# A change to a kernel

A Trainium2 kernel in raw Bass. Each change is traced through the code before it is run; then its result is given, and at the end why.

## The inputs

From the reference program:

~~~python
D_MODEL = 1024
BATCH = 1
SEQ = 256
DEPTH = 2
CHUNK = 64
MEM_LEN = 256
Q_BLOCK = 128
N_MIXERS = 2
DA_HEADS = 6
DA_HEAD_DIM = 64
DA_WIDTH = DA_HEADS * 2 * DA_HEAD_DIM
HG_HEADS = 6
HG_KEY_DIM = 128
HG_VAL_DIM = 128
HG_KEY_WIDTH = HG_HEADS * HG_KEY_DIM
HG_VAL_WIDTH = HG_HEADS * HG_VAL_DIM
MEM_HEADS = 4
MEM_HEAD_DIM = 64
MEM_WIDTH = MEM_HEADS * MEM_HEAD_DIM
MIX_WIDTH = DA_WIDTH + MEM_WIDTH
D_FF_DENSE = 2816
N_EXPERTS = 8
TOP_K = 2
D_FF_EXPERT = 3584
EPS = 1e-6
MASK_VALUE = -1e30
N_A = (DEPTH + 1) // 2
N_B = DEPTH // 2
F32 = jnp.float32
RET_HEADS = 4
RET_DK = 256
RET_DV = 512
RET_CHUNK = 128
MLA_HEADS = 8
MLA_NOPE = 128
MLA_ROPE = 64
MLA_V = 128
MLA_Q_RANK = 256
MLA_KV_RANK = 256
ATTN_Q_BLOCK = 128
MOBA_HEADS = 16
MOBA_DH = D_MODEL // MOBA_HEADS
MOBA_BLOCK = 256
MOBA_TOPK = 3
MOBA_Q_CHUNK = 32
ROPE_THETA = 10000.0
LN_EPS = 1e-5
RMS_EPS = 1e-6
NEG = -1e30
DN_ALPHA = (2.0 * DEPTH) ** 0.25
DN_BETA = (8.0 * DEPTH) ** -0.25
N_ODD = DEPTH // 2
def setup_inputs(seed=0):
    out = dict(first_inputs(seed))
    for name, value in second_inputs(seed + 1).items():
        if name != "x":
            out[name + "_2"] = value
    for name, value in third_inputs(seed + 2).items():
        if name != "x":
            out[name + "_3"] = value
    return out
def setup_inputs(seed=0):
    import zlib
    import numpy as np
    out = dict(_drawn_inputs(seed))
    spreads = {}
    factors = {'a_mem_norm': 8.0,
     'b_out_norm': 3.324,
     'b_mem_norm': 8.0,
     'q_norm_even_2': 8.0,
     'kv_norm_even_2': 8.0,
     'norm_post_3': 2.958,
     'mlstm_conv_b_3': 2.692}
    for name, (base, spread) in spreads.items():
        noise = np.random.default_rng([zlib.crc32(name.encode()), seed]).standard_normal(out[name].shape)
        drawn = base * np.exp(spread * noise) if base else spread * noise
        out[name] = __import__('jax').numpy.asarray(drawn.astype(out[name].dtype))
    for name, factor in factors.items():
        out[name] = (out[name] * factor).astype(out[name].dtype)
    return out
~~~

## The kernel

This version passes the check below. Parts that the changes do not touch are left out, as marked.

~~~python
from contextlib import ExitStack, contextmanager
import numpy as np
import concourse.bass as bass
from concourse import mybir
F32 = mybir.dt.float32
F32R = mybir.dt.float32r
I32 = mybir.dt.int32
U32 = mybir.dt.uint32
ACT = mybir.ActivationFunctionType
ALU = mybir.AluOpType
AX_X = mybir.AxisListType.X
ds = bass.ds
P = 128
S = 256
TT = S // P
D = 1024
DC = D // P
SLOTS = 3
SLOT = 4096
STAGE_SEMS = (range(148, 190), range(190, 232))
NEG = -1e30
# ... lines 22 to 31 left out
    causal = np.where(t[None, :] <= t[:, None], 0.0, NEG)
# ... lines 33 to 43 left out
    for half in (64, 32, 16, 8, 4, 2, 1):
# ... lines 45 to 55 left out
    half = np.zeros((P, P))
# ... lines 57 to 72 left out
    rows, at = [], {}
    def add(key, name, offset, n):
        at[key] = sum(r[2] for r in rows)
# ... lines 76 to 92 left out
COLUMN_ROWS, COL = column_table()
N_COLS = sum(r[2] for r in COLUMN_ROWS)
class Fields:
    pass
class Order:
    def __init__(self, eng, sem):
        self.eng, self.sem, self.n = eng, sem, 0
    def __call__(self, instruction):
        instruction.then_inc(self.sem, 1)
        self.n += 1
        self.eng.wait_ge(self.sem, self.n)
class Stage:
    def __init__(self, nc, block, stack, sems):
        self.nc, self.block, self.stack, self.sems, self.n = nc, block, stack, sems, 0
    def sem(self, name):
        s = self.stack.enter_context(self.nc.semaphore(name, num=self.sems[self.n]))
        self.n += 1
        return s
@contextmanager
def stage(k, name):
    nc = k.nc
    with ExitStack() as stack:
        with nc.Block(no_gpsimd_drain=True) as block:
            if k.used_sems:
                @block.gpsimd
                def _(pool):
                    pool.sem_clear(k.used_sems)
            sems = STAGE_SEMS[k.stages % 2]
            st = Stage(nc, block, stack, sems)
            st.name = name
            yield st
        k.stages += 1
        k.used_sems = range(sems[0], sems[0] + st.n) if st.n else None
def run(kind, w, c0, src, evict, on="act", count=1, width=512, nk=DC, k0=0, acc=1, n=S, tiles=TT,
        rows=P, loads=None, bias=None, pieces=None, source=None):
    half = nk // 2
# ... lines 129 to 137 left out
    r.kind, r.src, r.evict, r.on, r.count, r.width, r.nk = kind, src, evict, on, count, width, nk
    r.acc, r.n, r.tiles, r.rows, r.loads, r.bias = acc, n, tiles, rows, loads or whole, bias
# ... lines 140 to 151 left out
    r.pieces = pieces
# ... lines 153 to 164 left out
class Stream:
    def __init__(self, k):
        self.k = k
        self.jobs = []
        self.starts = []
        self.flat = []
        self.groups = self.halves = self.pairs = 0
        self.at = 0
# ... lines 173 to 181 left out
    def place(self, r, i, j):
        m, per = Fields(), r.per_turn
        m.r, m.j, m.i = r, j, i
        m.p = i * per + j
        m.number = i * per + (r.first + j)
        m.slot = (r.first + j) % SLOTS
        m.uses = i * (per // SLOTS) + (r.first + j) // SLOTS
        group = r.group + j // r.acc
        m.bank, m.before = group % SLOTS, i + group // SLOTS
        m.halves = i * (per * r.parts) + (r.halves + j * r.parts)
        m.pairs = i * (per * (r.parts == 2)) + (r.pairs + j * (r.parts == 2))
        return m
    def load(self, sp, r, i, j):
        m = self.place(r, i, j)
        if nonzero(m.uses):
            sp.wait_ge(self.k.panel_used, m.number - (SLOTS - 1))
        for dst, src in (r.loads(m.p) if r.kind != "experts" else r.expert_loads(i + j // r.per_turn, j % r.per_turn)):
            sp.dma_start(dst(self.k.ring[:, m.slot, :]), src).then_inc(self.k.panel_loaded[m.slot], 16)
# ... lines 200 to 219 left out
    def round_weights(self, act, m, halves=(0, 1)):
        k = self.k
        for h in halves[0:m.r.parts]:
            if h == 0:
                act.wait_ge(k.panel_loaded[m.slot], (m.uses + 1) * 32)
            if h == 0 and m.r.parts == 2:
                if nonzero(m.pairs):
                    act.wait_ge(k.first_half_used, m.pairs)
            elif nonzero(m.number):
                act.wait_ge(k.panel_used, m.number)
            b = h + 2 - m.r.parts
            src = m.r.part_view(k.ring[:, m.slot, :], m.j, h)
            k.nc.scalar.activation(self.part(k.w_hi, b, m), src, ACT.Copy).then_inc(k.hi_ready, 1)
    def rest_of_weights(self, dve, m, halves=(0, 1)):
        k = self.k
        for h in halves[0:m.r.parts]:
            dve.wait_ge(k.hi_ready, m.halves + (h + 1))
            b = h + 2 - m.r.parts
            src = m.r.part_view(k.ring[:, m.slot, :], m.j, h)
            k.nc.vector.tensor_tensor(self.part(k.w_lo, b, m), src, self.part(k.w_hi, b, m).bitcast(F32),
                                      ALU.subtract).then_inc(k.lo_ready, 1)
# ... lines 241 to 243 left out
    def each(self, eng, r, body):
        trips = r.count // SLOTS if r.count >= 2 * SLOTS and r.acc == 1 and r.group >= SLOTS else 0
        if trips:
            with eng.Fori(0, trips) as i:
                for j in range(SLOTS):
                    body(self.place(r, i, j))
        for p in range(trips * SLOTS, r.count):
            body(self.place(r, 0, p))
# ... lines 252 to 257 stand in the diff
            prepare(self.place(self.jobs[self.at + 1][0], 0, 0), (0,))
    def each_with_next(self, eng, runs, prepare, body, side, evict_first=False):
# ... lines 260 to 285 left out
    def products(self, pe, m, by_chunk=False):
# ... lines 287 to 292 left out
        src = r.source(m.p)
        nk, width = r.part_shape(m.j)
        for h in range(max(r.parts, 1)):
# ... lines 296 to 303 left out
            for o in range(width // P if r.kind == "F" else r.tiles):
# ... lines 305 to 313 left out
                for c in range(nk):
                    if by_chunk and h in (0, r.by_rows) and o == 0:
                        pe.wait_ge(self.features_split, first_row + c + 1)
                    if r.pieces and m.j < 2 * r.acc and h in (0, r.by_rows) and o == 0 and (first_row + c) % 4 == 0:
                        pe.wait_ge(self.source_split, 2 * r.pieces(m.j) + min(first_row + c, 4) // 4 + 1)
# ... lines 319 to 332 left out
    def stage(self, name, side=None, extra=(), source=(), features=None, norm=False):
# ... lines 334 to 371 left out
            def _(sp):
                for dst, src in extra:
                    sp.dma_start(dst, src).then_inc(extra_loaded, 16)
                self.ahead(sp)
                if extra:
                    sp.wait_ge(extra_loaded, 16 * len(extra))
                for step in steps.get("sp", ()):
                    step()
            @st.block.tensor
            def _(pe):
                beside = steps.get("pe")
                if features:
                    for c in range(DC):
                        turn(c)
                for r in runs:
                    if not beside and not features:
                        self.each(pe, r, lambda m: self.products(pe, m))
                        continue
                    for p in range(r.count):
                        self.products(pe, self.place(r, 0, p), by_chunk=features and r is runs[0] and p == 0)
                        if not beside:
                            continue
                        for step in beside.get(r.first - runs[0].first + p + 2, ()):
                            step()
            @st.block.scalar
            def _(act):
                self.each_with_next(act, runs, lambda m, halves=(0, 1): self.round_weights(act, m, halves),
                                    lambda m: evict(act, m, "act"), steps.get("act", {}))
            @st.block.vector
            def _(dve):
                self.each_with_next(dve, runs, lambda m, halves=(0, 1): self.rest_of_weights(dve, m, halves),
                                    lambda m: evict(dve, m, "dve"), steps.get("dve", {}), evict_first=norm)
            if "pool" in steps:
                @st.block.gpsimd
                def _(pool):
                    for step in steps["pool"]:
                        step()
        self.at += 1
def to_features(dst, c0=0, func=ACT.Copy, chunks=4, bias=None, scale=1.0):
    def evict(nc, banks, p):
        flat = banks.rearrange("p b n -> p (b n)")
# ... lines 413 to 421 left out
def to_tokens(dst, f0=0, width=512):
# ... lines 423 to 427 left out
        at = x[:, :, ds(p * 512, 512)]
# ... lines 429 to 432 left out
def column(k, key, c=0):
    return k.cols[:, COL[key] + c:COL[key] + c + 1]
def features_of(k, st, banks, x, out, gain=None, shift=None):
# ... lines 436 to 438 left out
    def chunk(c):
        return k.ps[:, banks[c // 2], (c % 2) * S:(c % 2 + 1) * S]
# ... lines 441 to 485 left out
def layer_scales(k, st, halves, w_gain, w_bias, moments=True):
    nc, x = k.nc, k.x
    run_ = k.stream.jobs[k.stream.at][0]
    rows_loaded, halves_summed = st.sem("rows_loaded"), st.sem("halves_summed")
    moments_ready, root_ready, scale_ready = st.sem("moments_ready"), st.sem("root_ready"), st.sem("scale_ready")
# ... lines 491 to 527 left out
    bank = k.stream.place(run_, 0, halves[1]).bank
# ... lines 529 to 553 left out
def scales_of(k, st, eps=1e-6):
    nc = k.nc
    squares_summed, half_ready, root_ready = st.sem("squares_summed"), st.sem("half_ready"), st.sem("root_ready")
    scale_ready = st.sem("scale_ready")
# ... lines 558 to 601 left out
def normed_features(k, name, x, out, gain=None, shift=None, eps=1e-6, second=None, zeros=None):
    nc = k.nc
    with stage(k, name) as st:
        squares_summed, mean_ready = st.sem("squares_summed"), st.sem("mean_ready")
        root_ready, scaled = st.sem("root_ready"), st.sem("scaled")
        transposed, dve_order = st.sem("transposed"), st.sem("dve_order")
# ... lines 608 to 611 left out
        def chunk(c):
            return k.ps[:, c // 2, (c % 2) * S:(c % 2 + 1) * S]
        if zeros is not None:
            zeroed = st.sem("zeroed")
            @st.block.gpsimd
            def _(pool):
                nc.gpsimd.memset(zeros, 0.0).then_inc(zeroed, 1)
                pool.wait_ge(zeroed, 1)
# ... lines 620 to 667 left out
        def _(pe):
            if gain is not None:
                pe.wait_ge(scaled, TT)
            for c in range(DC):
                for t in range(TT):
                    last = nc.tensor.transpose(k.ps[:, c // 2, (c % 2) * S + t * P:(c % 2) * S + (t + 1) * P],
                                               y[:, t, c * P:(c + 1) * P], k.ident[:, :])
                if c % 2:
                    last.then_inc(transposed, 1)
def feature_norm(k, name, x, heads, per, out, tmp, eps, pieces, center=False, gain=None, one_gain=None, shift=None,
                 gate=None):
    nc = k.nc
    with stage(k, name) as st:
        ones_ready, sums_ready = st.sem("ones_ready"), st.sem("sums_ready")
        centred, squared, squares_ready = st.sem("centred"), st.sem("squared"), st.sem("squares_ready")
        root_ready, dve_order, scaled = st.sem("root_ready"), st.sem("dve_order"), st.sem("scaled")
# ... lines 684 to 700 left out
        def _(pe):
# ... lines 702 to 709 left out
            for s in range(n + 1):
                if s < n and center:
                    if s >= 2:
                        pe.wait_ge(centred, s - 1)
                    total(x, 0, s).then_inc(sums_ready, 1)
                if s >= 1:
                    pe.wait_ge(squared, s)
                    if s >= 3:
                        pe.wait_ge(root_ready, s - 2)
                    total(tmp, 4, s - 1).then_inc(squares_ready, 1)
        @st.block.scalar
        def _(act):
            for s in range(n + 1):
                if s < n:
                    if center:
                        act.wait_ge(centred, s + 1)
                    nc.scalar.activation(of(tmp, s), of(x, s), ACT.Square).then_inc(squared, 1)
                if s >= 1:
# ... lines 728 to 730 left out
                    nc.scalar.activation(root(s - 1), sums(4, s - 1), ACT.Sqrt,
                                         bias=k.eps(eps)).then_inc(root_ready, 1)
            if shift is not None:
                for p in range(n):
                    act.wait_ge(scaled, p + 1)
                    for c in range(heads * per):
                        t0, t1 = pieces[p][1]
                        last = nc.scalar.activation(tmp[:, c, t0:t1], x[:, c, t0:t1], ACT.Silu, scale=gain(c),
                                                    bias=shift(c))
                    last.then_inc(silu_ready, 1)
        @st.block.vector
        def _(dve):
            o = Order(dve, dve_order)
            def finish(p):
                (h0, h1), (t0, t1) = pieces[p]
                dve.wait_ge(root_ready, p + 1)
                o(nc.vector.reciprocal(root(p), root(p)))
                plain = gate is None and gain is None
                dst = of(out, p) if plain else of(x, p)
# ... lines 750 to 773 left out
            for s in range(n + 1):
                if s < n and center:
                    dve.wait_ge(sums_ready, s + 1)
                    nc.vector.tensor_tensor(of(x, s), of(x, s), spread(sums(0, s), s), ALU.subtract).then_inc(centred, 1)
# ... lines 778 to 780 left out
                    finish(s - 1)
            if shift is not None:
# ... lines 783 to 788 stand in the diff
    u.scores, u.values, u.scale, u.mask, u.n, u.factor, u.floor = scores, values, scale, mask, n, factor, floor
    u.causal = causal
    u.tiles = [(1, 0, S), (0, S, P)] if causal else [(0, 0, n), (1, S, n)]
    u.blocks = [(0, P, 0, 0), (1, P, P, S)] if causal else \
        [(b, min(P, n - b * P), 0, b * S) for b in range(-(-n // P))]
    u.width = S + P if causal else len(u.blocks) * S
    return u
def attention(k, name, groups, work):
    nc = k.nc
    units = []
    for g, (us, r0, dv, dst, gate) in enumerate(groups):
# ... lines 800 to 806 left out
    with stage(k, name) as st:
        scores_ready, neg_max_ready, exp_done = st.sem("scores_ready"), st.sem("neg_max_ready"), st.sem("exp_done")
        norms_ready, transposed, pt_ready = st.sem("norms_ready"), st.sem("transposed"), st.sem("pt_ready")
        values_done, out_read, dve_order = st.sem("values_done"), st.sem("out_read"), st.sem("dve_order")
# ... lines 811 to 958 left out
        f0, half = (c - gu) * 4, rows(c) // 2
# ... lines 960 to 970 left out
    r.gu, r.tiles, r.experts, r.rows = gu, tiles, experts, rows
# ... lines 972 to 974 left out
    loaded = [nc.alloc_semaphore(f"ada_loaded{i}") for i in range(3)]
    used, order = st.sem("ada_used"), st.sem("ada_order")
    rows = w["w_ada_3"].rearrange("(k p) c -> p k c", p=P)
# ... lines 978 to 999 left out
def swiglu(k, name, x, h_in, hidden, gated, raw, weight=None, extra=(), beside=None, features=None):
    nc, stream = k.nc, k.stream
# ... lines 1002 to 1013 left out
        last = isinstance(e, int) and e == r.experts - 1
# ... lines 1015 to 1024 left out
        request, add = beside(st) if beside else (None, None)
# ... lines 1026 to 1029 left out
        def _(sp):
            for dst, src in extra:
                sp.dma_start(dst, src).then_inc(extra_loaded, 16)
            stream.ahead(sp)
            if extra:
                sp.wait_ge(extra_loaded, 16 * len(extra))
        if beside:
            @st.block.gpsimd
            def _(pool):
                for i in range(24):
                    request(i)
# ... lines 1041 to 1132 left out
EXPERTS, GATE_PANELS, DOWN_PANELS = 8, 14, 7
# ... lines 1134 to 1154 left out
    half = lambda pair_: tuple(x.rearrange("p c (s n) -> p (c s) n", s=2)[:, 0:DC, :] for x in pair_)
    picked_one = (one_tile("picked_one_hi", 14336, 8), one_tile("picked_one_lo", 15360, 8))
    v.picked = {2: (k.h, picked), 1: (half(k.h), picked_one)}
    both = pair("picked_both", 14336, 16)[:, :, 0:TURNED_ROOM]
# ... lines 1159 to 1170 left out
    v.gated = a(18432, 2, 512)
# ... lines 1172 to 1176 left out
    v.chosen, v.place, v.at, v.share = (a(20864 + 16 * i, 2, 8) for i in range(4))
    v.counts, v.ranks, v.order_f = (a(20928 + 8 * i, 1, 8)[:, 0, :] for i in range(3))
def routed_experts(k, v, x, final_gain):
    nc, stream = k.nc, k.stream
# ... lines 1181 to 1224 left out
    with stage(k, "experts") as st:
        dve_order, exp_ready, exps_done = st.sem("dve_order"), st.sem("exp_ready"), st.sem("exps_done")
# ... lines 1227 to 1235 left out
        root_ready, scale_ready = st.sem("root_ready"), st.sem("scale_ready")
# ... lines 1237 to 1510 left out
        def _(dve):
# ... lines 1512 to 1578 left out
            def normalise():
                dve.wait_ge(root_ready, 1)
                nc.vector.reciprocal(k.stat[:, 2:4], k.stat[:, 2:4]).then_inc(scale_ready, 1)
                dve.wait_ge(scale_ready, 1)
# ... lines 1583 to 1600 left out
            nc.vector.tensor_tensor(v.chosen, v.chosen, second, ALU.add).then_inc(chosen_ready, 1)
# ... lines 1602 to 1610 left out
            nc.vector.tensor_copy(k.order[:, :], v.order_f).then_inc(order_ready, 1)
# ... lines 1612 to 1659 left out
def load(k, name, pairs):
    with stage(k, name) as st:
        loaded = st.sem("loaded")
        @st.block.sync
        def _(sp):
            for dst, src in pairs:
                sp.dma_start(dst, src).then_inc(loaded, 16)
            sp.wait_ge(loaded, 16 * len(pairs))
LAM_INIT = 0.8 - 0.6 * float(np.exp(-0.3 * 0))
HEADS1 = 6
MEM_HEADS = 4
def plan_block1(k, w):
# ... lines 1672 to 1678 stand in the diff
    v.dense_gated, v.dense_raw = a(15360, 2, 512), a(16384, 2, 512)
    v.q, v.fz, v.i_tok, v.g = a(4096, 6), a(5632, 2, 768), a(7168, 2, 768), a(8704, 6)
    v.log_f, v.kT, v.qm_b = v.fz, a(10240, 6), a(11776, 2)
    v.levels, v.level_masks, v.decays = a(12288, 9, P), a(13440, 8, P), a(14464, 16, P)
    v.qe, v.ke, v.attn, v.cross = a(16512, 14, P), a(18304, 14, P), a(20096, 6, P), a(0, 4, P)
    v.k_tok, v.tmp_b, v.work_b = a(14464, 2, 768), a(16000, 6), a(17536, 6)
# ... lines 1685 to 1687 left out
    v.mem_pairs = [(k.pair_part("mem_a_hi", 4096, 8), k.pair_part("mem_a_lo", 12288, 8)),
                   (k.pair_part("mem_b_hi", 14336, 8), k.pair_part("mem_b_lo", 16384, 8))]
# ... lines 1690 to 1707 left out
    s.add([run("F", wb, 0, k.h, to_features(v.q)),
# ... lines 1709 to 1714 left out
           run("F", wb, 3072, k.h, to_features(v.qm_b, chunks=2, scale=0.125), width=256)])
    s.add([run("T", w["b_w_out"], 0, v.cat_parts[1:], add_to_residual(k.x), on="dve", count=2, pieces=lambda p: 0)])
    s.add([run("T", w["moe_router"], 0, k.h, to_tokens(k.logits, width=8), width=8)])
    s.add([routed_run(w["moe_w_gate_up"], w["moe_w_down"])])
# ... lines 1719 to 1725 stand in the diff
    for name, offset, n in COLUMN_ROWS:
        done = 0
        while done < n:
            m = min(n - done, P - r % P)
            src = w[name].flatten()[offset + done * P:offset + (done + m) * P].rearrange("(n d) -> n d", d=P)
# ... lines 1731 to 1773 stand in the diff
            nc.vector.memset(v.rows[:, 4, :], 0.0).then_inc(zeroed, 1)
            o(nc.vector.memset(k.eps_cols[:, 0:1], 1e-6))
            o(nc.vector.memset(k.eps_cols[:, 1:2], 1e-5))
            o(nc.vector.memset(k.ones_row[:, :], 1.0))
            o(nc.vector.memset(k.small[:, :], 0.0))
            dve.wait_ge(lam_loaded, 64)
            for i in range(2):
# ... lines 1781 to 1795 stand in the diff
        r = 64 * (h % 2)
        u = unit([(qm[r:r + 64, h // 2, :], km[r:r + 64, h // 2, :])],
                 lambda b, h=h: vm[:, b, h * 64:(h + 1) * 64])
        groups.append(([u], r, 64, cat[r:r + 64, 6 + h // 2, :], None))
    return groups
def hgrn_gates(k, v):
    nc = k.nc
    with stage(k, "hgrn_gates") as st:
        act_order, log_ready, keys_ready = st.sem("act_order"), st.sem("log_ready"), st.sem("keys_ready")
        transposed, dve_order = st.sem("transposed"), st.sem("dve_order")
# ... lines 1806 to 1810 left out
        def _(act):
            o = Order(act, act_order)
            nc.scalar.activation(v.k_tok.rearrange("p t n -> p (t n)"), fz, ACT.Sigmoid,
                                 scale=-1.0).then_inc(keys_ready, 1)
            o(nc.scalar.activation(t1, fz, ACT.Abs))
            o(nc.scalar.activation(t1, t1, ACT.Exp, scale=-1.0))
            nc.scalar.activation(t1, t1, ACT.Ln, bias=1.0).then_inc(log_ready, 1)
        @st.block.tensor
        def _(pe):
            for i in range(24):
                last = nc.tensor.matmul(k.ps[:, 6, i:i + 1], ada_sums[:, i * P:(i + 1) * P], k.ones[:, 0:1],
                                        start=True, stop=True)
            last.then_inc(ada_summed, 1)
            pe.wait_ge(keys_ready, 1)
            for h in range(HEADS1):
                for t in range(TT):
                    last = nc.tensor.transpose(k.ps[:, h // 2, (h % 2) * S + t * P:(h % 2) * S + (t + 1) * P],
                                               v.k_tok[:, t, h * P:(h + 1) * P], k.ident[:, :])
            last.then_inc(transposed, 1)
        @st.block.vector
        def _(dve):
            o = Order(dve, ada_order)
            dve.wait_ge(ada_summed, 1)
            o(nc.vector.tensor_tensor(ada, k.ps[:, 6, 0:24], k.cols[:, COL["shift"]:COL["shift"] + 24], ALU.add))
            nc.vector.scalar_tensor_tensor(ada[:, 8:16], ada[:, 8:16], 1.0,
                                           k.cols[:, COL["norm_pre_3"]:COL["norm_pre_3"] + 8], ALU.add, ALU.mult)
            dve.wait_ge(transposed, 1)
            nc.vector.tensor_copy(v.kT.rearrange("p c n -> p (c n)"),
                                  k.ps[:, 0:3, :].rearrange("p b n -> p (b n)"))
            dve.wait_ge(log_ready, 1)
            nc.vector.scalar_tensor_tensor(v.log_f.rearrange("p t n -> p (t n)"), fz, 0.0, t1, ALU.min,
                                           ALU.subtract)
def hgrn_attention(k, v):
    nc = k.nc
    n = HEADS1 * TT
    with stage(k, "hgrn_attention") as st:
        sums_ready, exp_done, decayed = st.sem("sums_ready"), st.sem("exp_done"), st.sem("decayed")
        scores_done, attn_ready = st.sem("scores_done"), st.sem("attn_ready")
        out_ready, out_read, dve_order = st.sem("out_ready"), st.sem("out_read"), st.sem("dve_order")
# ... lines 1850 to 1853 left out
        def _(pe):
            def exponents(m):
# ... lines 1856 to 1861 left out
                last.then_inc(sums_ready, 1)
# ... lines 1863 to 1894 left out
        def _(act):
            def copy_out(h):
                act.wait_ge(out_ready, h + 1)
                nc.scalar.activation(v.cat[:, h, :], k.ps[:, 7, (h % 2) * S:(h % 2 + 1) * S], ACT.Copy).then_inc(out_read, 1)
            for m in range(n):
                act.wait_ge(sums_ready, m + 1)
                if m >= 2:
                    act.wait_ge(decayed, m - 1)
                nc.scalar.activation(v.decays[:, (m % 2) * 8:(m % 2) * 8 + 8, :].rearrange("p l t -> p (l t)"),
                                     k.ps[:, 2 * (m % 2):2 * (m % 2) + 2, :].rearrange("p b n -> p (b n)"),
                                     ACT.Exp).then_inc(exp_done, 1)
                if m % 2 and m > 2:
                    copy_out((m - 3) // 2)
            copy_out(HEADS1 - 1)
        @st.block.vector
        def _(dve):
# ... lines 1911 to 1939 left out
            for m in range(n):
                if m + 1 < n:
                    decay(m + 1)
# ... lines 1943 to 1950 stand in the diff
    s.stage("in_a", features=(k.x, k.h, lambda i: column(k, "a_norm_mix", i)))
    groups = []
    for h in range(HEADS1):
        us = []
        for m in range(2):
            r = 64 * m
            us.append(unit([(v.qk[r:r + 64, h, :], v.qk[r:r + 64, 6 + h, :])],
                           lambda b, h=h: v.v_tok[:, b, h * P:(h + 1) * P],
# ... lines 1959 to 1967 stand in the diff
           features=(k.x, k.h, lambda i: column(k, "dense_norm", i)))
    s.stage("in_b", features=(k.x, k.h, lambda i: column(k, "b_norm_mix", i)), extra=[(v.levels.rearrange("p c n -> p (c n)"), c["levels"]),
                           (v.level_masks.rearrange("p c n -> p (c n)"), c["level_masks"])])
# ... lines 1971 to 1978 stand in the diff
            side=lambda st: scaled_tokens(k, st, k.x, v.gain_row), extra=[(v.slot_numbers, c["slots"])])
    routed_experts(k, v, k.x, w["final_norm"].flatten().partition_broadcast(P))
RET_HEADS, RET_DV = 4, 512
MLA_HEADS, MLA_NOPE, MLA_ROPE, MLA_V = 8, 128, 64, 128
# ... lines 1983 to 1991 left out
def plan_block2(k, w):
# ... lines 1993 to 1995 left out
    v.squares, v.cat, v.decay = a(7168, 4), a(12288, 24), a(16384, 8)
# ... lines 1997 to 2007 left out
    def twice(p):
        src = wi[:, 6656:6720].rearrange("(k p) c -> p k c", p=P)
# ... lines 2010 to 2020 left out
    scale = (MLA_NOPE + MLA_ROPE) ** -0.5
# ... lines 2022 to 2030 left out
    s.add([run("T", None, 0, v.cat_parts[0][1:], add_to_residual(k.x, DN_ALPHA), on="dve", count=6, acc=3,
               loads=rows_of_eight(w["w_out_even_2"]), source=lambda p: v.cat_parts[p % 3][1:],
               pieces=lambda p: p % 3)])
# ... lines 2034 to 2038 left out
    s.add([run("T", w["w_out_odd_2"], 0, v.cat2_parts[1:], add_to_residual(k.x, DN_ALPHA), on="dve", count=2,
               pieces=lambda p: 0)])
    return v
def rotation_tables(k, st, w, v):
# ... lines 2043 to 2052 left out
    flat = lambda x: x.rearrange("p c n -> p (c n)")
# ... lines 2054 to 2076 left out
def rotation(k, st, pieces, partner, cos, sin, turned, first, tables_ready=None):
# ... lines 2078 to 2080 left out
    flat = [(r, p) for r in runs for p in range(r.count)]
# ... lines 2082 to 2115 left out
    pieces = [(x[:, 4 * (i % 2):4 * (i % 2) + 4, :], i) for i, x in enumerate((v.rq, v.rq, v.rk, v.rk))]
# ... lines 2117 to 2119 left out
    pieces = [(x[:, 4 * (i % 2):4 * (i % 2) + 4, :], i) for i, x in enumerate((v.q2, v.q2, v.k2, v.k2))]
# ... lines 2121 to 2123 left out
    squared, sums_ready, root_ready = st.sem("latent_squared"), st.sem("latent_sums_ready"), st.sem("latent_root_ready")
    ones_ready, order, normed = st.sem("latent_ones_ready"), st.sem("latent_order"), st.sem("latent_normed")
    ones, root = k.diag[:, 0, :], k.norm_row[:, 0:512]
# ... lines 2127 to 2146 left out
        spread = root.rearrange("p (h n) -> p h n", h=2).unsqueeze(2).broadcast_to([P, 2, 2, S])
# ... lines 2148 to 2156 left out
    ones_ready, sums_ready, centred = st.sem("ones_ready"), st.sem("sums_ready"), st.sem("centred")
    squared, squares_ready, root_ready = st.sem("squared"), st.sem("squares_ready"), st.sem("root_ready")
    order, scaled = st.sem("order"), st.sem("scaled")
# ... lines 2160 to 2210 left out
    prepare, sums, centre, squares, square_sums, roots, finish, root_ready = retention_norm(k, st, v, lat_root_ready)
# ... lines 2212 to 2266 left out
        def _(dve):
            for h in range(RET_HEADS):
                dve.wait_ge(scores_ready, h + 1)
                if h >= 2:
                    dve.wait_ge(out_ready, h - 1)
                nc.vector.tensor_tensor(v.weights[:, 2 * (h % 2):2 * (h % 2) + 2, :],
                                        k.ps[:, h % 2, :].rearrange("p (b n) -> p b n", b=2),
                                        v.decay[:, 2 * h:2 * h + 2, :], ALU.mult).then_inc(decayed, 1)
        @st.block.scalar
        def _(act):
            for h in range(RET_HEADS):
                act.wait_ge(out_ready, h + 1)
                nc.scalar.activation(v.cat[:, 4 * h:4 * h + 4, :].rearrange("p c n -> p (c n)"),
                                     k.ps[:, 4 + 2 * (h % 2):6 + 2 * (h % 2), :].rearrange("p b n -> p (b n)"),
                                     ACT.Copy).then_inc(out_read, 1)
# ... lines 2282 to 2333 left out
    def F(c0, dst, key, func=ACT.Identity, count=1, chunks=4, width=512, first=0):
        return run("F", wi, c0, k.h, to_features(dst, func=func, chunks=chunks, bias=biased(key, first)), count=count,
                   width=width)
    def T(c0, dst, row_, count=1, width=512):
# ... lines 2338 to 2558 left out
        def _(dve):
            for j in range(2):
                for g in range(NSA_GROUPS):
                    t = v.ckv[:, 2 * j + g, :].rearrange("p (n l) -> p l n", l=16)
                    pe_ = k.cols[:, COL["pe"] + 32 * j:COL["pe"] + 32 * j + 32].unsqueeze(2)
                    for half in range(2):
                        nc.vector.tensor_tensor(
                            v.blocks[:, 32 * j + 16 * half:32 * j + 16 * half + 16, g * N_CMP:(g + 1) * N_CMP],
                            t[:, :, half:half + N_CMP],
                            pe_[:, 16 * half:16 * half + 16, :].broadcast_to([P, 16, N_CMP]), ALU.add)
        @st.block.scalar
        def _(act):
            act.dma_start(v.w2, w["nsa_cmp_w2_3"].rearrange("j (k p) c -> p (j k) c", p=P)).then_inc(loaded, 16)
            nc.scalar.activation(v.g3, v.g3, ACT.Sigmoid)
            act.wait_ge(loaded, 16)
# ... lines 2574 to 2596 left out
        def _(dve):
            dve.wait_ge(turned, 1)
            nc.vector.tensor_copy(v.hidden.rearrange("p c n -> p (c n)"),
                                  k.ps[:, 2, 0:8 * N_CMP]).then_inc(hidden_ready, 1)
            dve.wait_ge(ready, 1)
            nc.vector.tensor_copy(v.kc[:, 0, :], k.ps[:, 0, 0:2 * N_CMP])
            dve.wait_ge(ready, 2)
            nc.vector.tensor_copy(v.vc[0:N_CMP, :, :].rearrange("p g n -> p (g n)"), k.ps[0:N_CMP, 1, 0:2 * P])
# ... lines 2605 to 2633 left out
def gated_end(k, st, v, out):
# ... lines 2635 to 2645 left out
    def squares(half):
# ... lines 2647 to 2649 left out
        for t in range(TT):
            nc.scalar.activation(k.ps[:, 2 * free + t, :], v.o_tok[:, t, half * 512:(half + 1) * 512], ACT.Square,
                                 accum_out=k.stat[:, 2 * half + t:2 * half + t + 1]).then_inc(squares_summed, 1)
# ... lines 2653 to 2659 left out
    def mean():
        nc.vector.wait_ge(squares_summed, 2 * TT)
        nc.vector.tensor_tensor(k.stat[:, 4:6], k.stat[:, 0:2], k.stat[:, 2:4], ALU.add).then_inc(mean_ready, 1)
    def root():
        nc.scalar.wait_ge(mean_ready, 1)
        nc.scalar.activation(k.stat[:, 6:8], k.stat[:, 4:6], ACT.Sqrt, scale=1.0 / D,
                             bias=k.eps(1e-6)).then_inc(root_ready, 1)
    def finish():
        nc.vector.wait_ge(root_ready, 1)
        nc.vector.reciprocal(k.stat[:, 6:8], k.stat[:, 6:8]).then_inc(scale_ready, 1)
        nc.vector.wait_ge(scale_ready, 1)
# ... lines 2671 to 2681 left out
def block3(k, w, c, v, out):
# ... lines 2683 to 2686 left out
    feature_norm(k, "mlstm_norm", v.ya, LSTM_HEADS, 2, v.ya, v.squares_a, 1e-5,
                 [((h, h + 1), WHOLE) for h in range(LSTM_HEADS)], center=True,
                 gain=lambda i: column(k, "mlstm_norm_3", i), gate=v.ao)
# ... lines 2690 to 2697 left out
    feature_norm(k, "conformer_norm", v.u, 1, 8, v.yb, v.squares_b, 1e-5,
                 [((0, 1), (t * P, (t + 1) * P)) for t in range(TT)], center=True,
                 gain=lambda i: column(k, "conf_ln_g_3", i), shift=lambda i: column(k, "conf_ln_b_3", i), gate=v.bz)
# ... lines 2701 to 2717 left out
def build(nc, w, c, out, parts=(1, 2, 3)):
# ... lines 2719 to 2738 left out
    k.cols, k.rows = sb("cols", [P, 640]), k.xn
    k.norm_row = k.xn.rearrange("p t n -> p (t n)")
    k.diag = sb("diag", [P, TT, P])[:, :, :]
    k.half_stats, k.moments = sb("half_stats", [P, TT, 2, 6])[:, :, :, :], sb("moments", [P, TT, 2])[:, :, :]
    k.stat, k.soft = sb("stat", [P, 8]), sb("soft", [P, 2, 8])[:, :, :]
# ... lines 2744 to 2750 stand in the diff
    k.c_cols, k.lstm = sb("c_cols", [P, 32]), sb("lstm", [P, 56])
    k.i_f, k.g3 = sb("i_f", [P, TT, 8])[:, :, :], sb("g3", [P, TT, 24])[:, :, :]
    k.ps = nc.alloc_psum_tensor("ps", [P, 8, 512], F32)
# ... lines 2754 to 2809 left out
~~~

## The check

Each version is built for the chip and then run in the instruction-level simulator with its race detector on. The run must end, and the outputs must be finite and agree with the reference within bounds. A version can fail by a data race, a semaphore race, a deadlock, NaN or inf, wrong values, a read of memory that it has not written, or a refusal by the build. The simulator fills memory that was never written with NaN and refuses most reads of bytes that still belong to an earlier tile.

## Change 1, to the kernel above

~~~diff
--- before.py
+++ after.py
@@ -252,6 +252,8 @@
     def begins_early(self, i):
         return 0 < i < len(self.jobs) and self.jobs[i][0].parts == 2 and self.jobs[i][0].kind != "routed"
     def open_stage(self, prepare):
+        if self.at == 0:
+            return
         prepare(self.place(self.jobs[self.at][0], 0, 0), (1,) if self.begins_early(self.at) else (0, 1))
     def first_of_next(self, prepare):
         if self.begins_early(self.at + 1):
@@ -783,6 +785,63 @@
                 for p in range(n):
                     dve.wait_ge(silu_ready, p + 1)
                     nc.vector.tensor_tensor(of(out, p), of(tmp, p), of(gate, p), ALU.mult)
+def head_norm(k, name, x, gain, tmp, gate=None):
+    nc = k.nc
+    rows = HEADS1 * TT
+    pick = k.norm_row[:, 0:2 * rows - 1]
+    spread = k.norm_row[0:rows, P:P + rows * P].rearrange("p (r n) -> p r n", r=rows)
+    root = k.norm_row[0:rows, P + rows * P:2 * P + rows * P]
+    flat = lambda y, p: y[:, 2 * p:2 * p + 2, :].rearrange("p h n -> p (h n)")
+    pairs = HEADS1 // 2
+    with stage(k, name) as st:
+        dve_order, pick_ready, spread_ready = st.sem("dve_order"), st.sem("pick_ready"), st.sem("spread_ready")
+        squared, sums_ready, root_ready = st.sem("squared"), st.sem("sums_ready"), st.sem("root_ready")
+        scale_ready, scale_spread, gated = st.sem("scale_ready"), st.sem("scale_spread"), st.sem("gated")
+        @st.block.scalar
+        def _(act):
+            nc.scalar.activation(k.stat[:, 0:1], k.eps(1e-6), ACT.Sqrt)
+            for p in range(pairs):
+                nc.scalar.activation(flat(tmp, p), flat(x, p), ACT.Square).then_inc(squared, 1)
+            act.wait_ge(sums_ready, 1)
+            nc.scalar.activation(root, k.ps[0:rows, 6, 0:P], ACT.Sqrt, bias=k.eps_cols[0:rows, 0:1]).then_inc(root_ready, 1)
+        @st.block.tensor
+        def _(pe):
+            pe.wait_ge(pick_ready, 1)
+            for h in range(HEADS1):
+                pe.wait_ge(squared, h // 2 + 1)
+                for t in range(TT):
+                    r = TT * h + t
+                    last = nc.tensor.matmul(k.ps[0:rows, 6, 0:P], pick[:, rows - 1 - r:2 * rows - 1 - r],
+                                            tmp[:, h, t * P:(t + 1) * P], start=(r == 0), stop=(r == rows - 1))
+            last.then_inc(sums_ready, 1)
+            pe.wait_ge(spread_ready, 1)
+            pe.wait_ge(scale_ready, 1)
+            for p in range(pairs):
+                for i in range(2 * TT):
+                    last = nc.tensor.matmul(k.ps[:, p, i * P:(i + 1) * P], spread[:, 2 * TT * p + i, :], root,
+                                            start=True, stop=True)
+                last.then_inc(scale_spread, 1)
+        @st.block.vector
+        def _(dve):
+            o = Order(dve, dve_order)
+            o(nc.vector.memset(pick, 0.0))
+            nc.vector.memset(pick[:, rows - 1:rows], 1.0 / P).then_inc(pick_ready, 1)
+            nc.vector.tensor_copy(spread, k.ident[0:rows, 0:rows].unsqueeze(2).broadcast_to([rows, rows, P])
+                                  ).then_inc(spread_ready, 1)
+            if gate is not None:
+                for p in range(pairs):
+                    dve.wait_ge(squared, p + 1)
+                    nc.vector.scalar_tensor_tensor(flat(x, p), flat(x, p), gain, flat(gate, p), ALU.mult,
+                                                   ALU.mult).then_inc(gated, 1)
+            dve.wait_ge(root_ready, 1)
+            nc.vector.reciprocal(root, root).then_inc(scale_ready, 1)
+            for p in range(pairs):
+                dve.wait_ge(scale_spread, p + 1)
+                if gate is not None:
+                    dve.wait_ge(gated, p + 1)
+                    nc.vector.tensor_tensor(flat(x, p), flat(x, p), k.ps[:, p, :], ALU.mult)
+                else:
+                    nc.vector.scalar_tensor_tensor(flat(x, p), flat(x, p), gain, k.ps[:, p, :], ALU.mult, ALU.mult)
 WHOLE = (0, S)
 def unit(scores, values, scale=1.0, mask=None, causal=False, n=S, factor=None, floor=False):
     u = Fields()
@@ -1672,7 +1731,7 @@
     a = k.area
     v = Fields()
     v.km, v.vm, v.cat = [a(0, 2), a(1024, 2)], [a(512, 2), a(1536, 2)], a(2048, 8)
-    v.mem_tok = a(6144, 2, 1024)
+    v.mem_tok, v.lam_in = a(6144, 2, 1024), a(11520, 4, 64)
     v.qk, v.v_tok, v.qm = a(4096, 12), a(7168, 2, 768), a(8704, 2)
     v.alibi, v.work, v.tmp, v.rows = a(9216, 6, S + P), a(12288, 6), a(13312, 6), a(14848, 5, P)
     v.dense_hidden = (k.pair_part("dense_hidden_hi", 4096, 22), k.pair_part("dense_hidden_lo", 9728, 22))
@@ -1719,7 +1778,7 @@
     return v
 def setup(k, w, c, v):
     nc = k.nc
-    small = [(k.ident, "ident"), (k.ones, "ones"), (k.upper, "upper"), (k.causal, "causal"),
+    small = [(k.ones, "ones"), (k.upper, "upper"), (k.causal, "causal"),
              (k.pair_rot, "pair_rot"), (k.half_rot, "half_rot"), (k.freq, "freq"), (k.cmp_mask, "cmp_mask"),
              (k.experts, "experts")]
     pieces, r = [], 0
@@ -1731,43 +1790,72 @@
             pieces.append((v.rows[r % P:r % P + m, r // P, :], src))
             r += m
             done += m
-    last_rows = N_COLS % P
-    lam = k.lam_in
+    lam = v.lam_in
+    (high_a, low_a), (high_b, low_b) = v.mem_pairs
+    gain_a, gain_b = (lambda i: column(k, "a_mem_norm", i)), (lambda i: column(k, "b_mem_norm", i))
+    first_panel = k.stream.place(k.stream.jobs[0][0], 0, 0)
     with stage(k, "setup") as st:
-        loaded, rows_loaded, lam_loaded = st.sem("loaded"), st.sem("rows_loaded"), st.sem("lam_loaded")
-        zeroed, transposed, order = st.sem("zeroed"), st.sem("transposed"), st.sem("order")
+        mem_loaded, ident_loaded, loaded = st.sem("mem_loaded"), st.sem("ident_loaded"), st.sem("loaded")
+        rows_loaded, rows_by_sp, lam_loaded = st.sem("rows_loaded"), st.sem("rows_by_sp"), st.sem("lam_loaded")
+        zeroed, order, columns_ready = st.sem("zeroed"), st.sem("order"), st.sem("columns_ready")
+        rows_turned, mem_turned = st.sem("rows_turned"), st.sem("mem_turned")
         lam_sums, lam_exps = st.sem("lam_sums"), st.sem("lam_exps")
+        mean_ready, root_ready, mem_scaled = st.sem("mean_ready"), st.sem("root_ready"), st.sem("mem_scaled")
+        mem_high = st.sem("mem_high")
         more_rows_loaded = nc.alloc_semaphore("more_rows_loaded")
+        def chunk(c):
+            return k.ps[:, c // 2, (c % 2) * S:(c % 2 + 1) * S]
         @st.block.sync
         def _(sp):
+            sp.dma_start(v.mem_tok, w["mem"].rearrange("(t p) d -> p t d", p=P)).then_inc(mem_loaded, 16)
+            sp.dma_start(k.ident[:, :], c["ident"]).then_inc(ident_loaded, 16)
+            sp.wait_ge(zeroed, 1)
+            for dst, src in pieces[2::3]:
+                sp.dma_start(dst, src).then_inc(rows_by_sp, 16)
             sp.dma_start(k.x[:, :, :], w["x"].rearrange("(t p) d -> p t d", p=P)).then_inc(loaded, 16)
-            sp.dma_start(v.mem_tok, w["mem"].rearrange("(t p) d -> p t d", p=P)).then_inc(loaded, 16)
             for dst, name in small:
                 sp.dma_start(dst[:, :], c[name]).then_inc(loaded, 16)
             k.stream.load_range(sp, 0, SLOTS)
-            sp.wait_ge(loaded, 16 * (2 + len(small)))
+            sp.wait_ge(loaded, 16 * (1 + len(small)))
         @st.block.scalar
         def _(act):
-            act.wait_ge(zeroed, 1)
-            for dst, src in pieces[0::2]:
-                act.dma_start(dst, src).then_inc(rows_loaded, 16)
             for i, name in enumerate(("a_lam_q1", "a_lam_k1", "a_lam_q2", "a_lam_k2")):
                 act.dma_start(lam[:, i, :], w[name].flatten().partition_broadcast(P)).then_inc(lam_loaded, 16)
+            act.wait_ge(zeroed, 1)
+            for dst, src in pieces[0::3]:
+                act.dma_start(dst, src).then_inc(rows_loaded, 16)
             act.wait_ge(lam_sums, 1)
             nc.scalar.activation(k.small[:, 2:4], k.small[:, 0:2], ACT.Exp).then_inc(lam_exps, 1)
+            act.wait_ge(mean_ready, 1)
+            nc.scalar.activation(k.stat[:, 4:6], k.stat[:, 2:4], ACT.Sqrt).then_inc(root_ready, 1)
+            act.wait_ge(columns_ready, 1)
+            for c in range(DC):
+                act.wait_ge(mem_turned, c // 2 + 1)
+                nc.scalar.activation(high_a[:, c, :], chunk(c), ACT.Identity, scale=gain_a(c)).then_inc(mem_high, 1)
+                nc.scalar.activation(high_b[:, c, :], chunk(c), ACT.Identity, scale=gain_b(c)).then_inc(mem_high, 1)
+            k.stream.round_weights(act, first_panel)
         @st.block.gpsimd
         def _(pool):
             pool.wait_ge(zeroed, 1)
-            for dst, src in pieces[1::2]:
+            for dst, src in pieces[1::3]:
                 pool.dma_start(dst, src).then_inc(more_rows_loaded, 16)
         @st.block.tensor
         def _(pe):
-            pe.wait_ge(rows_loaded, 16 * len(pieces[0::2]))
-            pe.wait_ge(more_rows_loaded, 16 * len(pieces[1::2]))
-            pe.wait_ge(loaded, 16 * (2 + len(small)))
+            pe.wait_ge(ident_loaded, 16)
+            pe.wait_ge(rows_by_sp, 16 * len(pieces[2::3]))
+            pe.wait_ge(rows_loaded, 16 * len(pieces[0::3]))
+            pe.wait_ge(more_rows_loaded, 16 * len(pieces[1::3]))
             for i in range(5):
-                last = nc.tensor.transpose(k.ps[:, i // 4, (i % 4) * P:(i % 4 + 1) * P], v.rows[:, i, :], k.ident[:, :])
-            last.then_inc(transposed, 1)
+                last = nc.tensor.transpose(k.ps[:, 4 + i // 4, (i % 4) * P:(i % 4 + 1) * P], v.rows[:, i, :],
+                                           k.ident[:, :])
+            last.then_inc(rows_turned, 1)
+            pe.wait_ge(mem_scaled, TT)
+            for c in range(DC):
+                for t in range(TT):
+                    last = nc.tensor.transpose(chunk(c)[:, t * P:(t + 1) * P], k.xn[:, t, c * P:(c + 1) * P],
+                                               k.ident[:, :])
+                if c % 2:
+                    last.then_inc(mem_turned, 1)
         @st.block.vector
         def _(dve):
             o = Order(dve, order)
@@ -1781,15 +1869,39 @@
                 o(nc.vector.tensor_tensor(lam[:, 2 * i, :], lam[:, 2 * i, :], lam[:, 2 * i + 1, :], ALU.mult))
                 o(nc.vector.tensor_reduce(k.small[:, i:i + 1], lam[:, 2 * i, :], AX_X, ALU.add))
             nc.vector.memset(k.small[:, 4:5], 0.0).then_inc(lam_sums, 1)
+            dve.wait_ge(mem_loaded, 16)
+            for t in range(TT):
+                for half in range(2):
+                    o(nc.vector.bn_stats(k.half_stats[:, t, half, :], v.mem_tok[:, t, half * 512:(half + 1) * 512]))
+            for t in range(TT):
+                o(nc.vector.bn_aggr(k.moments[:, t, :], k.half_stats[:, t, :, :].rearrange("p h n -> p (h n)")))
+            mean, variance = k.moments[:, :, 0], k.moments[:, :, 1]
+            o(nc.vector.tensor_tensor(mean, mean, mean, ALU.mult))
+            nc.vector.scalar_tensor_tensor(k.stat[:, 2:4], mean, 1e-6, variance, ALU.add, ALU.add).then_inc(mean_ready, 1)
             dve.wait_ge(lam_exps, 1)
             o(nc.vector.tensor_tensor(k.neg_lam[:, 0:1], k.small[:, 3:4], k.small[:, 2:3], ALU.subtract))
             o(nc.vector.tensor_scalar(k.neg_lam[:, 0:1], k.neg_lam[:, 0:1], LAM_INIT, None, ALU.subtract))
             o(nc.vector.tensor_copy(k.neg_lam[:, 1:2], k.neg_lam[:, 0:1]))
-            dve.wait_ge(transposed, 1)
-            o(nc.vector.tensor_copy(k.cols[:, 0:512], k.ps[:, 0, :]))
-            o(nc.vector.tensor_copy(k.cols[:, 512:640], k.ps[:, 1, 0:P]))
+            dve.wait_ge(root_ready, 1)
+            o(nc.vector.reciprocal(k.stat[:, 6:8], k.stat[:, 4:6]))
+            for t in range(TT):
+                nc.vector.tensor_scalar(k.xn[:, t, :], v.mem_tok[:, t, :], k.stat[:, 6 + t:7 + t], None,
+                                        ALU.mult).then_inc(mem_scaled, 1)
+            dve.wait_ge(rows_turned, 1)
+            nc.vector.tensor_copy(k.cols[:, 0:512], k.ps[:, 4, :])
+            o(nc.vector.tensor_copy(k.cols[:, 512:640], k.ps[:, 5, 0:P]))
             at = COL["a_subln"]
-            o(nc.vector.tensor_scalar(k.cols[:, at:at + 1], k.cols[:, at:at + 1], 1.0 - LAM_INIT, None, ALU.mult))
+            nc.vector.tensor_scalar(k.cols[:, at:at + 1], k.cols[:, at:at + 1], 1.0 - LAM_INIT, None,
+                                    ALU.mult).then_inc(columns_ready, 1)
+            dve.wait_ge(columns_ready, 1)
+            for c in range(DC):
+                dve.wait_ge(mem_high, 2 * c + 1)
+                nc.vector.scalar_tensor_tensor(low_a[:, c, :], chunk(c), gain_a(c), high_a[:, c, :].bitcast(F32),
+                                               ALU.mult, ALU.subtract)
+                dve.wait_ge(mem_high, 2 * c + 2)
+                nc.vector.scalar_tensor_tensor(low_b[:, c, :], chunk(c), gain_b(c), high_b[:, c, :].bitcast(F32),
+                                               ALU.mult, ALU.subtract)
+            k.stream.rest_of_weights(dve, first_panel)
 def memory_groups(k, qm, km, vm, cat):
     groups = []
     for h in range(MEM_HEADS):
@@ -1943,8 +2055,6 @@
                 mask(m)
 def block1(k, w, c, v):
     nc, s = k.nc, k.stream
-    normed_features(k, "mem_norms", v.mem_tok, v.mem_pairs[0], lambda i: column(k, "a_mem_norm", i),
-                    second=(v.mem_pairs[1], lambda i: column(k, "b_mem_norm", i)))
     s.stage("mem_kv", extra=[(v.alibi.rearrange("p c n -> p (c n)"), c["alibi"]),
                              (k.c_cols[:, 0:8], w["c_3"].flatten().rearrange("(k p) -> p k", p=P))],
             side=lambda st: input_scales(k, st))
@@ -1959,9 +2069,7 @@
                            mask=v.alibi[:, h, :], causal=True, factor=k.neg_lam[:, :] if m else None))
         groups.append((us, 0, P, v.cat[:, h, :], None))
     attention(k, "diff_attention", groups + memory_groups(k, v.qm, v.km[0], v.vm[0], v.cat), v.work)
-    head_pairs = [((h, h + 2), WHOLE) for h in range(0, HEADS1, 2)]
-    feature_norm(k, "subln", v.cat[:, 0:6, :], 6, 1, v.cat[:, 0:6, :], v.tmp, 1e-6, head_pairs,
-                 one_gain=column(k, "a_subln"))
+    head_norm(k, "subln", v.cat[:, 0:6, :], column(k, "a_subln"), v.tmp)
     s.stage("out_a", source=[v.cat_parts], side=lambda st: residual_scales(k, st), norm=True)
     swiglu(k, "dense", k.x, k.h, v.dense_hidden, v.dense_gated, v.dense_raw,
            beside=lambda st: modulation_sums(k, st, w, v),
@@ -1971,8 +2079,7 @@
     hgrn_gates(k, v)
     hgrn_attention(k, v)
     attention(k, "memory_attention_b", memory_groups(k, v.qm_b, v.km[1], v.vm[1], v.cat), v.work_b)
-    feature_norm(k, "out_norm_b", v.cat[:, 0:6, :], 6, 1, v.cat[:, 0:6, :], v.tmp_b, 1e-6, head_pairs,
-                 one_gain=column(k, "b_out_norm"), gate=v.g)
+    head_norm(k, "out_norm_b", v.cat[:, 0:6, :], column(k, "b_out_norm"), v.tmp_b, gate=v.g)
     s.stage("out_b", source=[v.cat_parts], side=lambda st: residual_scales(k, st), norm=True,
             extra=[(v.gain_row, w["moe_norm"].partition_broadcast(P))])
     s.stage("router", features=(k.x, k.h, lambda i: column(k, "moe_norm", i)),
@@ -2744,7 +2851,6 @@
     k.small, k.small_u = sb("small", [P, 64]), sb("small_u", [P, 16], U32)
     k.eps_cols, k.ones_row, k.neg_lam = sb("eps_cols", [P, 2]), sb("ones_row", [1, P]), sb("neg_lam", [P, TT])
     k.eps = lambda e: k.eps_cols[:, 0:1] if e == 1e-6 else k.eps_cols[:, 1:2]
-    k.lam_in = k.xn[:, 0, 0:256].rearrange("p (i n) -> p i n", i=4)
     k.logits, k.expert_weights = sb("logits", [P, TT, 8])[:, :, :], sb("expert_weights", [P, TT, 8])[:, :, :]
     k.order = sb("order", [P, 8], I32)
     k.pos = sb("positions", [P, S], I32)
~~~

### Trace

1. Hunks in order.
- `open_stage`: returns when `self.at == 0`.
- New `head_norm`: uses `k.norm_row` (columns 0:23, 128:1664, 1664:1792), `k.stat[:, 0:1]`, banks 0-2 and 6, and nine semaphores.
- `plan_block1`: `v.lam_in` at area 11520.
- `setup`: `ident` leaves `small`; row loads are split three ways; the memory norm moves in (`k.xn`, `k.stat`, `half_stats`, `moments`, banks 0-3); the rows now turn in banks 4-5; the first weight panel is rounded here.
- `block1`: drops `mem_norms`, and calls `head_norm` twice in place of `feature_norm`.
- `build`: drops `k.lam_in`.

2. Does skipping `open_stage` at 0 lose or double a preparation? At 0, `begins_early` is false (`0 < i`), so the old call was `prepare(place(jobs[0][0], 0, 0), (0, 1))`. Setup now runs `round_weights(act, first_panel)` and `rest_of_weights(dve, first_panel)` with default halves `(0, 1)` on the same place. For that panel `number`, `uses`, `pairs` and `halves` are all 0. ACT waits only for `panel_loaded[slot] >= 32`; DVE waits for `hi_ready` 1, then 2 if there are two parts. The counters end as the old call left them. SP issues the panel load in `load_range(sp, 0, SLOTS)`, which depends only on `zeroed`. The body of `each_with_next` is left out, but a printed line shows what `open_stage` itself prepares, and that is matched.

3. Setup space. Offsets are fp32 columns: `lam_in` 11520..11776, `mem_tok` 6144..8192, `rows` 14848..15488. The pairs: a_hi 4096..6144, a_lo 12288..14336, b_hi 14336..16384, b_lo 16384..18432. So b_hi overlies `v.rows`. Can ACT write `high_b` while PE still reads the rows? ACT has `act.wait_ge(columns_ready, 1)`. That increment sits on a DVE instruction after `dve.wait_ge(rows_turned, 1)`, and `rows_turned` is on the fifth transpose. The Trainium skill's TensorE page has matmuls complete in program order, so all five reads are finished. PE had itself waited for every row DMA. The overlap is ordered.

4. Row loads. `pieces[0::3]` goes to ACT, `[1::3]` to Pool and `[2::3]` to SP, a full partition of the list. Each waits for `zeroed`, set by the memset of `v.rows[:, 4, :]`. PE waits for the three full counts on three separate semaphores, so no partial DMA count can satisfy a wait early. `ident_loaded` is separate, 16. `loaded` now counts x plus eight small entries: nine DMAs, wait 16*(1+8). `last_rows` has no remaining use in the visible setup. The semaphores number 17, within 42.

5. Deadlock in setup? DVE: `zeroed`, lam loads, `lam_sums`, `mem_loaded`, `mean_ready`, wait `lam_exps`, wait `root_ready`, `mem_scaled` twice, wait `rows_turned`, `columns_ready`, then `mem_high`. ACT: lam DMAs, wait `zeroed`, row DMAs, wait `lam_sums`, `lam_exps`, wait `mean_ready`, `root_ready`, wait `columns_ready`, then `mem_turned`. PE: rows first, `rows_turned`, then `mem_scaled >= 2`. Rows need only the `ident` DMA and DMAs behind `zeroed`. Every wait looks back to something already reachable, so no cycle.

6. Arithmetic. `mean` is squared in place under `o`; then (mean² + 1e-6) + variance, the mean square plus eps. ACT roots columns 2:4 into 4:6, DVE inverts into 6:8 under `o`, and each tile is scaled by `k.stat[:, 6 + t]`. The pointer-scalar stale-read hazard on the VectorE page is met by that wait. `k.xn` is free since the lam inputs moved to `v.lam_in`. `lam_sums` follows `o`-waited reductions.

7. Columns. The first `tensor_copy` of 512 columns carries no increment; the second has `o`. The skill calls the VectorE queue strict FIFO, and a held output hazard makes the next start after the pipe empties, but read visibility needs a semaphore. The wait on the second copy plus one instruction in between covers the first, before `a_subln` is scaled. `columns_ready` is then awaited by both ACT and DVE before they read gains.

8. Memory chunks. For c = 0, ACT waits `mem_turned` 1 (bank 0 complete) and writes `high_a`, `high_b`, two increments. DVE waits for 1, then 2; the middle, c = 4, waits for 9 and 10; c = 7 for 15 and 16. `mem_turned` reaches 4 and ACT's last wait is 4. PE writes a later bank while ACT and DVE read an earlier one. But is there a bank conflict between ACT reading `chunk(c)` for `high_b` and DVE reading the same chunk for `low_a`? They are concurrent reads of one bank. The PSUM page says colliding reads raise an error on silicon, reads against reads included. Bytes are not written by either, so no memory value depends on order in a byte-level race check; whether the simulator models read-read bank collisions is not shown. This stays open as a risk. The removed `normed_features` body is left out, so its pattern cannot be compared.

9. `head_norm` sums. rows = 12. `pick` is 23 columns, zeroed under `o`, then column 11 set to 1/128. For r = 0 the slice is 11:23, the one in position 0; r = 5 gives 6:18, position 5; r = 11 gives 0:12, position 11. Each matmul adds to all 12 partitions of bank 6, zero outside its own row. `start` only at r = 0, `stop` at 11: one group, no other group in bank 6 during it. `squared` waits run 1..3, matching the three pair squares.

10. Spreading. `spread[q, r, n] = ident[q, r]`, so lhsT [12, 128] against `root` [12, 128] gives root row r on all 128 partitions. For p = 1, i = 3: r = 7, that is head 3, tile 1; its target columns 384:512 of bank 1 match `flat(x, 1)` with heads 2 and 3. The last is p = 2, r = 11. Later `start=True` matmuls in a bank clear bits, not data. `norm_row` is 2048 wide and the end is 1792, with no overlap among the three views.

11. `head_norm` order. PE reads `spread` after `spread_ready` and `root` after `scale_ready`, which is on the reciprocal that follows `root_ready`. DVE reads bank p after `scale_spread` p+1, while PE is in bank p+1. The gated form overwrites `x` only after `squared >= p + 1`, which ACT raised on its read of that pair, and the second product waits on `gated`. Without a gate, `x` is overwritten after all squares. Operands: one PSUM tensor input per DVE instruction, SBUF inputs all starting at partition 0, bias sliced to 12 rows like `root`.

12. Is the result the same? x·gain·gate·root against the earlier norm with `one_gain` and `gate`; the middle of `feature_norm` is left out, yet its parameters name the same factors. Each head has 128 features, matching 1/P, and eps is column 0 of `eps_cols`, set in setup. `k.stat[:, 0:1]` is a throwaway table-warming write.

13. Removed stage: `mem_kv` reads `mem_pairs` after setup's block has ended, and the alternating semaphore ranges follow `k.stages` on their own. `v.alibi` ends at 11520, where `lam_in` begins.

14. Forecast: a pass is expected. The riskiest new access is `high_b` over `v.rows`, closed by `act.wait_ge(columns_ready, 1)`. The remaining doubt is concurrent ACT and DVE reads of one PSUM bank (step 8), which would show as B if counted.

Verdict before the run: it passes the check (chance of passing: 85 in 100).

### Result

The version failed with a data race.

~~~text
PsumBankConflict: PSUM bank conflict (core 0): DVE READ(ps) and the earlier Activation READ(ps) both use PSUM bank 0, partitions 0-31, and nothing orders them: the earlier instruction is Activation instruction #23 and engine DVE is only synchronized with Activation instructions through #20.
Prior Instruction I-150 : ACT Activation out=[dt.float32r@mem_b_hi_69_set+256:[[2048, 128], [1, 256]]] in=[dt.float32@ps_set+256:[[4096, 128], [1, 256]], 0, dt.float32@cols_set+25:[[640, 128], [1, 1]], 0] func=ActivationFunctionType.Identity  update:S[mem_high]++1
Current Instruction I-272 : DVE TensorScalarPtr wait:S[mem_high]>=1 out=[dt.float32r@mem_a_lo_68_set:[[2048, 128], [1, 256]]] in=[dt.float32@ps_set:[[4096, 128], [1, 256]], dt.float32@cols_set+8:[[640, 128], [1, 1]], dt.float32@mem_a_hi_67_set:[[2048, 128], [1, 256]]] op0=AluOpType.mult reverse0=False op1=AluOpType.subtract reverse1=False apply_transpose=False is_tensor_scalar_addr=False is_scalar_tensor_tensor=True is_tensor_tensor_scan=False negate_second_output=False 
~~~

## Trying a fix

Step 8 found this ACT/DVE read pair in one bank. I-150, Activation #23, reads `ps_set+256`, chunk 1, for `high_b`; I-272 reads chunk 0 for `low_a` after `mem_high` 1, synchronized through #20. Both chunks fill bank 0, so DVE needs all four ACT reads finished first.

~~~diff
--- before.py
+++ after.py
@@ -1896,8 +1896,7 @@
             dve.wait_ge(columns_ready, 1)
             for c in range(DC):
-                dve.wait_ge(mem_high, 2 * c + 1)
+                dve.wait_ge(mem_high, 4 * (c // 2) + 4)
                 nc.vector.scalar_tensor_tensor(low_a[:, c, :], chunk(c), gain_a(c), high_a[:, c, :].bitcast(F32),
                                                ALU.mult, ALU.subtract)
-                dve.wait_ge(mem_high, 2 * c + 2)
                 nc.vector.scalar_tensor_tensor(low_b[:, c, :], chunk(c), gain_b(c), high_b[:, c, :].bitcast(F32),
                                                ALU.mult, ALU.subtract)
~~~

DVE now waits for counts 4, 8, 12 and 16, one per bank, and ACT raises exactly 16. Afterwards ACT touches only later banks, and it never waits on DVE within this loop, so no cycle arises. PE finishes each bank before ACT starts it. `head_norm` gives each bank from PE to one reader. A second fault in the stages not yet reached, especially left-out ones, remains the main risk. Chance of passing: 84 in 100.

The patched version passed the check.

The run confirms that one handover per bank removes the conflict; no chip ran it. The patch cures the fault and keeps the change. It gives up DVE's overlap with ACT within a bank, but ACT may still work in later banks. "Step 8 found this ACT/DVE read pair" is inexact: step 8 named `high_b` and `low_a` of the same chunk, and the reported pair is chunk 1 against chunk 0.

## Why change 1 failed

The PSUM page of the Trainium skill forbids two engines to use one bank and quadrant at once, reads included, so the order must be kept per bank, not per chunk. Before the change, DVE alone read PSUM in `setup`, and the memory norm ran in a stage of its own.

A chip would be harmed if the reads overlap: the page measures ScalarE-read with VectorE-read as raising the error, with mostly wrong data.

The trace in hindsight. Step 8 went wrong. It cited the page's rule that read-read counts, and then left the conflict open because "whether the simulator models read-read bank collisions is not shown". The rule does not depend on what the simulator models. With the rule on the page and the missing order in the code, the forecast should have been a failure.

The step also looked for a conflict only within one chunk. With `c // 2`, chunks 0 and 1 share a bank, and ACT runs ahead with no wait on DVE. The waits that it listed were counted correctly, but it did not ask which ACT reads of the neighbouring chunk they leave unordered. Moving DVE's first wait to `2 * c + 2` would have ordered the pair that it named and not the pair reported.

Step 14 named the `high_b` over `v.rows` overlap as riskiest; that one is ordered by `columns_ready`, and the patched version keeps it.

To carry over. When a change lets ScalarE and VectorE both read a PSUM result, list every pair of their accesses by bank, neighbouring chunks in the same bank included, and find the wait that orders each pair even when both only read.
